# A change to a kernel

A Trainium2 kernel in raw Bass. Each change is traced through the code before it is run; then its result is given, and at the end why.

## The inputs

From the reference program:

~~~python
D_MODEL = 1024
BATCH = 1
SEQ = 256
DEPTH = 2
HEAD_DIM = 64
D_MIX = D_MODEL
SSM_WIDTH = D_MIX // 4
SSM_CH = 16
SSM_GROUPS = SSM_WIDTH // SSM_CH
SSM_STATE = 64
ATTN_HEADS = (D_MIX - SSM_WIDTH) // (2 * HEAD_DIM)
MLA_HEADS = ATTN_HEADS
MLA_NOPE = HEAD_DIM
MLA_ROPE = HEAD_DIM // 2
MLA_V = HEAD_DIM
MLA_Q_RANK = 192
MLA_KV_RANK = 128
NSA_HEADS = ATTN_HEADS
NSA_KV_HEADS = 2
NSA_REP = NSA_HEADS // NSA_KV_HEADS
NSA_DIM = HEAD_DIM
CMP_BLOCK = 32
CMP_STRIDE = 16
SEL_BLOCK = 64
SEL_TOPN = 8
WINDOW = 256
REL_BUCKETS = 32
REL_MAX_DIST = 128
XATTN_HEADS = 4
XATTN_DIM = D_MODEL // XATTN_HEADS
MEM_TOKENS = 256
FF_DENSE = 2816
N_EXPERTS = 8
TOP_K = 2
FF_EXPERT = 3584
Q_BLOCK = 128
ROPE_THETA = 10000.0
EPS = 1e-6
NEG_INF = -1e30
FORCE = 1e9
N_DENSE = (DEPTH + 1) // 2
N_MOE = DEPTH // 2
MLA_WIDTH = MLA_HEADS * MLA_V
NSA_WIDTH = NSA_HEADS * NSA_DIM
IN_COLS = sum(IN_SPLITS)
kernel_name = "hymba_s5_mla_nsa_moe_trunk"
~~~

The reference program's inputs, by name, type and shape:

~~~text
x: float32 [1, 256, 1024]
mem: float32 [1, 256, 1024]
w_in: float32 [2, 1024, 1778]
w_out: float32 [2, 1024, 1024]
mix_norm: float32 [2, 1024]
out_norm: float32 [2, 1024]
ssm_a_re: float32 [2, 16, 64]
ssm_a_im: float32 [2, 16, 64]
ssm_b_re: float32 [2, 16, 64, 16]
ssm_b_im: float32 [2, 16, 64, 16]
ssm_c_re: float32 [2, 16, 16, 64]
ssm_c_im: float32 [2, 16, 16, 64]
ssm_d: float32 [2, 256]
ssm_log_dt: float32 [2, 16]
ssm_w_glu: float32 [2, 256, 256]
mla_q_norm: float32 [2, 192]
mla_w_uq: float32 [2, 192, 576]
mla_kv_norm: float32 [2, 128]
mla_w_ukv: float32 [2, 128, 768]
nsa_cmp_pe: float32 [2, 2, 32, 64]
nsa_cmp_w1: float32 [2, 2, 2048, 64]
nsa_cmp_w2: float32 [2, 2, 64, 64]
rel_bias: float32 [32, 6]
xattn_norm: float32 [2, 1024]
mem_norm: float32 [2, 1024]
xattn_wq: float32 [2, 1024, 1024]
xattn_wkv: float32 [2, 1024, 2048]
xattn_wo: float32 [2, 1024, 1024]
ffn_norm: float32 [2, 1024]
dense_w_gate: float32 [1, 1024, 2816]
dense_w_up: float32 [1, 1024, 2816]
dense_w_down: float32 [1, 2816, 1024]
moe_router: float32 [1, 1024, 8]
moe_w_gate: float32 [1, 8, 1024, 3584]
moe_w_up: float32 [1, 8, 1024, 3584]
moe_w_down: float32 [1, 8, 3584, 1024]
final_norm: float32 [1024]
~~~

## The kernel

This version passes the check below. Parts that the changes do not touch are left out, as marked.

~~~python
import math
from contextlib import ExitStack
import concourse.bass as bass
from concourse import mybir
import numpy as np
ALU = mybir.AluOpType
ACT = mybir.ActivationFunctionType
AX = mybir.AxisListType
F32 = mybir.dt.float32
F32R = mybir.dt.float32r
U32 = mybir.dt.uint32
I32 = mybir.dt.int32
P = 128
D = 1024
KD = D // P
T = 256
TT = T // P
# ... lines 18 to 25 left out
XH = 4
# ... lines 27 to 33 left out
RING = 6
SLOT = 2048
COMMON = 27
DENSE_CHUNKS = 3 * DENSE_PIECES
MOE_CHUNKS = 3 * MOE_PIECES
LAYER_CHUNKS = COMMON + DENSE_CHUNKS
assert LAYER_CHUNKS % RING == 0 and MOE_CHUNKS % RING == 0
CHUNKS = LAYER_CHUNKS + COMMON + NE * MOE_CHUNKS
MOE_FIRST = LAYER_CHUNKS + COMMON
# ... lines 43 to 49 left out
C_MIX, C_OUT, C_XN, C_MEM, C_FFN = 0, 8, 16, 24, 32
# ... lines 51 to 60 left out
JOBS = []
def _job(name, eng, chunk=None):
    JOBS.append((name, eng, chunk))
for _i in range(4):
    _job(f"hT{_i}", "dve")
for _i, (_n, _e) in enumerate((("u", "act"), ("zA", "act"), ("zB", "act"), ("q0", "dve"), ("q1", "dve"))):
# ... lines 67 to 81 left out
for _i in range(LEAD):
    _job(f"s{_i}", "dve")
for _i in range(HEADS):
    if _i + LEAD < HEADS:
        _job(f"s{_i + LEAD}", "dve")
    if _i in MEMK:
        _job(f"mk{MEMK[_i]}", "act", 7 + MEMK[_i])
    if _i in STATES:
# ... lines 90 to 95 left out
for _i in range(2):
# ... lines 97 to 99 left out
for _i in range(2, 4):
    _job(f"yT{_i}", "dve")
for _i in range(2):
    _job(f"wo{_i}_0", "dve")
# ... lines 104 to 113 stand in the diff
        _job(f"xp{_i + 1}", "dve")
    _job(f"xo{_i}", "dve")
# ... lines 116 to 123 stand in the diff
PLAIN = [j[0] for j in JOBS if j[2] is None]
INDEX_STEPS = 18
# ... lines 126 to 137 left out
def trunk(nc, x, mem, weights, lparams, consts, onehot, relb, fgain, out, scratch, routed, expert_out, mem_cols):
    with ExitStack() as ctx:
# ... lines 140 to 145 left out
        def sem(name):
            return ctx.enter_context(nc.semaphore(name))
        ring = sb("ring", [P, RING, SLOT])
        attn = sb("attn", [P, 3 * SLOT])
        h = sb("h", [P, TT, D])
        row = sb("row", [P, TT, D])
        col = sb("col", [P, KD, T])
# ... lines 153 to 172 left out
        small = sb("small", [P, 512])
# ... lines 174 to 184 left out
        upper = over("upper", [P, 3, SLOT], "attn")
        lower = over("lower", [P, RING, SLOT], "ring")
        colu = over("colu", [P, KD, T], "xv")
        coll = over("coll", [P, KD, T], "xk")
        xeu = [over("xeu0", [P, KD, P], "xk"), over("xeu1", [P, KD, P], "col")]
        xel = [over("xel0", [P, KD, P], "g"), over("xel1", [P, KD, P], "col", KD * P)]
        htu = over("htu", [P, 2, 512], "big", 1024)
        htl = over("htl", [P, 2, 512], "pt")
        colr = over("colr", [P, KD, T], "col")
        memr = over("memr", [P, KD, T], "memraw")
        xor = over("xor", [P, KD, T], "big", KD * T)
# ... lines 196 to 205 left out
        ident = cs("ident")
# ... lines 207 to 209 left out
        half = cs("half")
        cols = lpv("cols")
# ... lines 212 to 232 left out
        w1f = lpv("w1")
# ... lines 234 to 240 left out
        xq = big[:, 0, :, :]
        xo = big[:, 1, :, :]
        ss = small[:, 0:8]
        rstd = small[:, 8:16]
# ... lines 245 to 255 left out
        ssh = small[:, 436:440]
        xsc = small[:, 440:442]
        banks = [ctx.enter_context(nc.psum_tensor(f"bank{i}", [P, 512], F32)) for i in range(8)]
        ob = [banks[5], banks[6]]
        yb = banks[7]
        landed = [sem(f"landed{i}") for i in range(RING)]
        weights_used = sem("weights_used")
# ... lines 263 to 276 left out
        act_drained = lsem("act_drained")
        dve_drained = lsem("dve_drained")
# ... lines 279 to 282 left out
        ss_ready = lsem("ss_ready")
        rstd_ready = lsem("rstd_ready")
        z_ready = lsem("z_ready")
        scan_ready = lsem("scan_ready")
        ar1 = sem("ar1")
# ... lines 288 to 290 left out
        row_ready = lsem("row_ready")
# ... lines 292 to 309 left out
        gu_done = sem("gu_done")
# ... lines 311 to 318 stand in the diff
        hT_done = sem("hT_done")
        ffn_added = sem("ffn_added")
# ... lines 321 to 324 left out
        moe = [ExpertPass(moe_sems, i) for i in range(2)]
# ... lines 326 to 334 left out
        def bank(name):
            return banks[index(name) % ROT]
        def wait_free(eng, l, name):
# ... lines 338 to 340 left out
            old, by, _ = JOBS[n]
            eng.wait_ge(act_drained[l] if by == "act" else dve_drained[l], DRAINS[by].index(old) + 1)
        def wait_tile(eng, l, name):
            c = JOBS[index(name)][2]
            if c is None:
                eng.wait_ge(mm_done[l], PLAIN.index(name) + 1)
            else:
                eng.wait_ge(weights_used, l * LAYER_CHUNKS + RING + c + 1)
        def wait_drained(eng, l, name):
            by = JOBS[index(name)][1]
            eng.wait_ge(act_drained[l] if by == "act" else dve_drained[l], DRAINS[by].index(name) + 1)
        def kv_group(i):
            return (i % NH) // 3
        def f32(ap):
            return ap.bitcast(F32)
        def split_product(pe, to, x_up, x_lo, w_up, w_lo, start, stop):
            pe.matmul(to, x_up, w_up, start=start, stop=False, skip_group_check=True)
            pe.matmul(to, x_up, w_lo, start=False, stop=False, skip_group_check=True)
            return pe.matmul(to, x_lo, w_up, start=False, stop=stop, skip_group_check=True)
# ... lines 360 to 365 left out
        def layer_chunk_upper(act, l, c):
            act.wait_ge(landed[c % RING], 16 * (LAYER_CHUNKS // RING * l + c // RING + 1))
            if c >= 2:
# ... lines 369 to 405 stand in the diff
                        ins.then_inc(gu_done, 1)
                ins.then_inc(weights_used, 1)
            def turn(i, n):
                pe.wait_ge(hid_done, TT * n + TT)
# ... lines 410 to 428 stand in the diff
                part(i + 1, 0, n + 1)
# ... lines 430 to 437 stand in the diff
            with pe.Fori(1, (DENSE_PIECES - 1) // 2) as r:
# ... lines 439 to 443 left out
            pe.wait_ge(weights_used, RING + LAYER_CHUNKS)
        lg = bigf[:, 3072:3088].rearrange("p (t e) -> p t e", t=TT)
# ... lines 446 to 451 left out
        wd = bigf[:, 3168:3176]
        router = cs("router")
# ... lines 454 to 463 stand in the diff
            pe.matmul(banks[6][:, 0:8], before, sel[:, 0, :], start=True, stop=True)
            pe.matmul(banks[6][:, 8:16], before, sel[:, 1, :], start=True, stop=False)
            pe.matmul(banks[6][:, 8:16], ones, sel[:, 0, :], start=False, stop=True)
            pe.matmul(banks[6][:, 16:24], ones, sel[:, 0, :], start=True, stop=False)
            pe.matmul(banks[6][:, 16:24], ones, sel[:, 1, :], start=False, stop=True).then_inc(route_pe, 1)
            pe.wait_ge(route, 2)
# ... lines 470 to 483 left out
        N = MOE_PIECES
# ... lines 485 to 491 stand in the diff
                    w = slice(k * 512, (k + 1) * 512)
                    kk = 4 * half + k
                    ins = split_product(pe, banks[i % 2][:, :], xeu[buf][:, kk, :], xel[buf][:, kk, :], up[:, w], lo[:, w],
                                        half == 0 and k == 0, half == 1 and k == 3)
                ins.then_inc(used, 1)
# ... lines 497 to 501 left out
            def down(i, g, start=False, stop=False, final=False):
                up, lo = operands(3 * i + 2 if final else 3 * i + 4, 3 * g + (3 if final else 5))
                pe.wait_ge(m["ht"], m.at("ht", g + 1))
                for f in range(2):
                    x = slice(f * P, (f + 1) * P)
                    for nn in range(2):
                        w = slice(f * 1024 + nn * 512, f * 1024 + (nn + 1) * 512)
                        ins = split_product(pe, banks[3 + nn][:, :], htu[:, i % 2, x], htl[:, i % 2, x], up[:, w], lo[:, w],
# ... lines 510 to 515 stand in the diff
                        ins = pe.matmul(banks[5 + k // 4][:, (k % 4) * P:(k % 4 + 1) * P], row[:, t, k * P:(k + 1) * P], oh[:, t, :],
# ... lines 517 to 562 left out
            gather_first()
# ... lines 564 to 570 stand in the diff
                    ins = split_product(pe, banks[0][:, :], xeu[0][:, kk, :], xel[0][:, kk, :], up[:, w], lo[:, w],
                                        half == 0 and k == 0, half == 1 and k == 3)
                ins.then_inc(used, 1)
# ... lines 574 to 576 left out
            expert(NE - 2, 0, NE // 2)
# ... lines 578 to 589 stand in the diff
                    else:
# ... lines 591 to 602 stand in the diff
                silu(i + 1, n + 1)
# ... lines 604 to 611 stand in the diff
            up(4)
            step(0, 0)
            step(1, 1)
            with act.Fori(1, (DENSE_PIECES - 1) // 2 - 1) as r:
                step(0, 2 * r, r)
                step(1, 2 * r + 1, r)
            step(DENSE_PIECES - 3, DENSE_PIECES - 3)
            step(DENSE_PIECES - 2, DENSE_PIECES - 2, chunks=1)
            copy_units(DENSE_PIECES - 1, DENSE_PIECES - 1)
        def moe_act(act, m, used, base, land, first, features):
# ... lines 622 to 628 stand in the diff
            def copy_units(i, g):
                act.wait_ge(m["htr"], m.at("htr", g + 1))
                act.activation(htu[:, i % 2, 0:256], banks[2][:, 0:256], ACT.Copy).then_inc(m["ht_up"], 1)
            def copy_onehot():
                act.wait_ge(m["oh_t"], m.at("oh_t", 1))
                act.activation(ohT, banks[7][:, 0:256], ACT.Copy).then_inc(m["oh"], 1)
            def gathered(e, buf):
                act.wait_ge(m["gathered"], m.at("gathered", e + 1))
                for k in range(KD):
                    act.activation(xeu[buf][:, k, :], banks[5 + k // 4][:, (k % 4) * P:(k % 4 + 1) * P], ACT.Copy,
                                   scale=cols[:, C_FFN + k:C_FFN + k + 1]).then_inc(m["xe_up"], 1)
            def expert_rows(e, chunks):
                act.wait_ge(used, base + chunks)
# ... lines 642 to 653 left out
            def expert(e, buf, more=True):
# ... lines 655 to 664 left out
                else:
                    copy_onehot()
                    step(0, e, N - 2, c=3 * (N - 2) + 5, chunks=1)
# ... lines 668 to 673 stand in the diff
            up(2, 0)
# ... lines 675 to 678 left out
            with act.Fori(0, NE // 2 - 1) as pair:
                expert(2 * pair, 0)
# ... lines 681 to 687 stand in the diff
                for t in range(TT):
# ... lines 689 to 698 stand in the diff
                product(i + 1, n + 1)
# ... lines 700 to 712 stand in the diff
            low(4)
# ... lines 714 to 721 left out
            for c in range(2):
                layer_chunk_lower(dve, 1, c)
            dve.wait_ge(weights_used, RING + LAYER_CHUNKS)
# ... lines 725 to 731 stand in the diff
                n[0] += 1
# ... lines 733 to 739 stand in the diff
                    link(dve.max_index(idx[:, :], eight[:, 0:8], lg[:, t, :]))
                    if choice is oh1:
# ... lines 742 to 753 left out
            link(dve.tensor_copy(cnt, banks[6][:, 16:24]))
# ... lines 755 to 760 stand in the diff
            link(dve.tensor_scalar(wd[:, 2:4], wd[:, 0:2], 1.0, None, ALU.add))
            link(dve.reciprocal(wd[:, 2:4], wd[:, 2:4]))
# ... lines 763 to 766 left out
        def moe_dve(dve, m, tile, first, routing):
# ... lines 768 to 772 left out
            def gathered(e, buf):
                for k in range(KD):
                    if k % 4 == 0:
                        dve.wait_ge(m["xe_up"], m.at("xe_up", KD * e + k + 4))
# ... lines 777 to 779 left out
            def low(c, e, n=0):
                lower_part(dve, first, c, m["upper"], m.at("upper", MOE_CHUNKS * e + c + 1 + n), m["split"])
# ... lines 782 to 823 left out
            def add_last():
                dve.wait_ge(m["merged"], m.at("merged", 4))
                for t in range(TT):
                    for nn in range(2):
                        q = 2 * t + nn
                        dve.wait_ge(m["scat"], m.at("scat", q + 1))
                        hs = h[:, t, nn * 512:(nn + 1) * 512]
# ... lines 831 to 839 stand in the diff
            low(3, 0)
            low(4, 0)
# ... lines 842 to 848 left out
        def moe_pool(pool, m, tile):
            places = cs("iota")[:, tile * P:(tile + 1) * P]
            n = [0]
            def link(ins):
                n[0] += 1
                ins.then_inc(m["index"], 1)
                pool.wait_ge(m["index"], m.at("index", n[0]))
# ... lines 856 to 861 stand in the diff
            pool.tensor_tensor(choice[:, :, 1, :], sel, oh1, ALU.subtract)
# ... lines 863 to 944 left out
        def _(pe):
# ... lines 946 to 958 left out
            def transpose_rows(stage, src=row, tiles=range(4)):
                for i in tiles:
                    for t in range(TT):
                        turn_blocks(stage, src, (i,), t)
# ... lines 963 to 965 left out
            def features_out(name, c, x_up, x_lo, stage=None):
                up, lo = split_chunk(c)
                wait_free(pe, l, name)
                for m in range(2):
                    for k in range(KD):
                        if stage and m == 0 and k % 2 == 0:
                            wait_drained(pe, l, f"{stage}T{k // 2}")
                        w = slice(k * 256 + m * P, k * 256 + (m + 1) * P)
                        ins = split_product(pe, bank(name)[:, m * T:(m + 1) * T], up[:, w], lo[:, w],
                                            x_up[:, k, :], x_lo[:, k, :], k == 0, k == KD - 1)
                finish(name, ins)
# ... lines 977 to 1026 left out
            for l in range(L):
# ... lines 1028 to 1218 left out
                pe.wait_ge(row_ready[l], 4)
# ... lines 1220 to 1226 left out
                tokens_out("wo1", 17, colr, xor, (0,))
                wait_drained(pe, l, "wo0_1")
# ... lines 1229 to 1237 stand in the diff
                        for m in range(2):
# ... lines 1239 to 1244 stand in the diff
                    for kt in range(2):
                        for t in range(TT):
# ... lines 1247 to 1250 left out
                for i in range(XH):
# ... lines 1252 to 1255 left out
                    for m in range(2):
                        for kt in range(2):
                            a = i * 256 + m * P
# ... lines 1259 to 1275 stand in the diff
            with pe.If(v == 1):
                moe_pe(pe, moe[1], weights_used, CHUNKS)
# ... lines 1278 to 1280 left out
        def _(act):
            A = act.activation
            seq = [0]
            def link(ins):
                seq[0] += 1
                ins.then_inc(act_seq, 1)
                act.wait_ge(act_seq, seq[0])
            def drained(ins):
                ins.then_inc(act_drained[l], 1)
# ... lines 1290 to 1303 stand in the diff
                    for k in range(2):
                        kk = 2 * i + k
                        ins = A(to[:, kk, :], bank(f"{stage}T{i}")[:, k * T:(k + 1) * T], ACT.Copy,
                                scale=cols[:, gain + kk:gain + kk + 1])
                    ins.then_inc(tr_upper[l], 1)
            act.wait_ge(p_pool, 1)
            for t in range(TT):
                A(row[:, t, :], row[:, t, :], ACT.Copy, scale=rstd[:, 6 + t:7 + t]).then_inc(p_act, 1)
            for i in range(4):
# ... lines 1313 to 1315 left out
                A(memraw[:, 2 * i:2 * i + 2, :], banks[i][:, :], ACT.Copy).then_inc(p_act, 1)
            for l in range(L):
# ... lines 1318 to 1324 left out
                A(par[:, 0, :], cols[:, C_LDT:C_LDT + 8], ACT.Exp).then_inc(trig_ready[l], 1)
# ... lines 1326 to 1417 left out
                def memory_values(m, t):
                    wait_tile(act, l, f"mv{m}_{t}")
                    drained(A(xv[:, t, m * 512:(m + 1) * 512], bank(f"mv{m}_{t}")[:, :], ACT.Copy))
                wait_tile(act, l, "gl")
                drained(A(pt[:, 0, :], bank("gl")[:, :], ACT.Tanh, scale=0.5))
                layer_chunk_upper(act, l, MEM_VALUES + 2)
                memory_values(0, 0)
                act.wait_ge(rstd_ready[l], 3)
                for s, (a, n) in enumerate(((0, 256), (256, 384), (640, 384))):
                    ins = A(row[:, 0, a:a + n], row[:, 0, a:a + n], ACT.Copy, scale=rstd[:, 2 * s:2 * s + 1])
                ins.then_inc(row_ready[l], 1)
# ... lines 1429 to 1438 left out
                transposes_upper(l, "x", C_XN, (0, 1))
# ... lines 1440 to 1451 stand in the diff
                    for t in range(TT):
# ... lines 1453 to 1477 stand in the diff
                moe_act(act, moe[1], weights_used, RING + CHUNKS, landed, CHUNKS, lambda: None)
# ... lines 1479 to 1481 left out
            for t in range(TT):
                A(row[:, t, :], h[:, t, :], ACT.Copy, scale=rstd[:, t:t + 1]).then_inc(f_act, 1)
        @block.vector
        def _(dve):
            seq = [0]
            def link(ins):
                seq[0] += 1
                ins.then_inc(dve_seq, 1)
                dve.wait_ge(dve_seq, seq[0])
            def drained(ins):
                ins.then_inc(dve_drained[l], 1)
            def settled(name):
                dve.wait_ge(dve_drained[l], DRAINS["dve"].index(name) + 1)
            def tt(out, a, b, op):
                return dve.tensor_tensor(out, a, b, op)
            def squares(src, junk, to):
                return dve.tensor_tensor_reduce(junk, src, src, 1.0, 0.0, ALU.mult, ALU.add, to)
            def mean_eps(a, n, width):
                return dve.tensor_scalar(ss[:, a:a + n], ss[:, a:a + n], 1.0 / width, EPS, ALU.mult, ALU.add)
            def transposes_lower(stage, to, gain, n, tiles=range(4), up=colr):
                for i in tiles:
                    dve.wait_ge(tr_upper[l], n + i + 1)
                    for k in range(2):
                        kk = 2 * i + k
                        ins = dve.scalar_tensor_tensor(to[:, kk, :], bank(f"{stage}T{i}")[:, k * T:(k + 1) * T],
                                                       cols[:, gain + kk:gain + kk + 1], f32(up[:, kk, :]),
                                                       ALU.mult, ALU.subtract)
                    drained(ins)
# ... lines 1510 to 1516 left out
            def scale_rows(n):
                dve.wait_ge(rstd_ready[l], n)
                dve.tensor_scalar(row[:, 1, :], h[:, 1, :], rstd[:, 1:2], None, ALU.mult).then_inc(row_ready[l], 1)
# ... lines 1520 to 1537 left out
            for l in range(L):
# ... lines 1539 to 1769 left out
                mean_eps(2, 4, 384).then_inc(ss_ready[l], 1)
                layer_chunk_lower(dve, l, MEM_VALUES + 2)
                dve.wait_ge(rstd_ready[l], 3)
                for s, (a, n) in enumerate(((0, 256), (256, 384), (640, 384))):
                    ins = dve.tensor_scalar(row[:, 1, a:a + n], row[:, 1, a:a + n], rstd[:, 2 * s + 1:2 * s + 2], None, ALU.mult)
                ins.then_inc(row_ready[l], 1)
                layer_chunk_lower(dve, l, MEM_VALUES + 3)
                layer_chunk_lower(dve, l, 15)
                def add_half(stage, n, t):
                    wait_tile(dve, l, f"{stage}{n}_{t}")
                    hs = h[:, t, n * 512:(n + 1) * 512]
                    drained(tt(hs, hs, bank(f"{stage}{n}_{t}")[:, :], ALU.add))
                def half_squares(stage, n, t):
                    settled(f"{stage}{n}_{t}")
                    hs = h[:, t, n * 512:(n + 1) * 512]
                    return squares(hs, w1f[:, t * D + n * 512:t * D + (n + 1) * 512], ssh[:, 2 * n + t:2 * n + t + 1])
# ... lines 1786 to 1804 stand in the diff
                layer_chunk_lower(dve, l, 17)
# ... lines 1806 to 1817 left out
                row_mean()
# ... lines 1819 to 1827 stand in the diff
                    dve.scalar_tensor_tensor(xnm[:, 2 * i:2 * i + 2], xmx[:, 2 * i:2 * i + 2], -1.0, xsc,
                                             ALU.mult, ALU.mult).then_inc(xmax_ready[l], 1)
                def over_sums(i):
                    wait_drained(dve, l, f"xs{i}")
                    link(dve.reciprocal(xri[:, 2 * i:2 * i + 2], xsum[:, 2 * i:2 * i + 2]))
                    for t in range(TT):
                        p = xprob[:, i % 3, t * T:(t + 1) * T]
                        ins = dve.tensor_scalar(p, p, xri[:, 2 * i + t:2 * i + t + 1], None, ALU.mult)
                    ins.then_inc(xprob_ready[l], 1)
                def probabilities_drain(i):
                    wait_tile(dve, l, f"xp{i}")
# ... lines 1839 to 1846 stand in the diff
                    if i + 1 < XH:
                        probabilities_drain(i + 1)
                    if i == 0:
                        layer_chunk_lower(dve, l, 24)
# ... lines 1851 to 1862 stand in the diff
                moe_dve(dve, moe[1], 1, CHUNKS, lambda: None)
            with dve.Else():
                dve.nop()
            for t in range(TT):
                squares(h[:, t, :], bigf[:, t * D:(t + 1) * D], ss[:, t:t + 1]).then_inc(f_dve, 1)
            dve.wait_ge(f_dve, 2)
            mean_eps(0, 2, D).then_inc(f_dve, 1)
            dve.wait_ge(fg_landed, 16)
            for t in range(TT):
                dve.wait_ge(f_act, t + 1)
                tt(row[:, t, :], row[:, t, :], fg, ALU.mult).then_inc(final_ready, 1)
        @block.gpsimd
        def _(pool):
            seq = [0]
            def link(ins):
                seq[0] += 1
                ins.then_inc(pool_seq, 1)
                pool.wait_ge(pool_seq, seq[0])
            def tt(out, a, b, op):
                return pool.tensor_tensor(out, a, b, op)
# ... lines 1883 to 1889 left out
            for l in range(L):
# ... lines 1891 to 1909 left out
                pool.wait_ge(ss_ready[l], 2)
# ... lines 1911 to 1922 left out
                pool.wait_ge(ss_ready[l], 3)
                power(0, 6, rstd_ready[l])
                pool.wait_ge(ss_ready[l], 4)
                power(0, 2, rstd_ready[l])
                pool.wait_ge(ss_ready[l], 5)
# ... lines 1928 to 1933 stand in the diff
                    pool.memset(gz, 0.0).then_inc(p_pool, 1)
                    pool.wait_ge(p_pool, 2)
                    pool.dma_start(routed[0:NE * P, :].rearrange("(e p) n -> p e n", p=P),
                                   gz.unsqueeze(1).broadcast_to([P, NE, D])).then_inc(zeroed, 16)
# ... lines 1938 to 1940 left out
                else:
                    pool.dma_start(fg, fgain.broadcast_to([P, D])).then_inc(fg_landed, 16)
# ... lines 1943 to 2010 left out
        for now, after in zip(flat, flat[1:]):
# ... lines 2012 to 2113 left out
~~~

## The check

Each version is built for the chip and then run in the instruction-level simulator with its race detector on. The run must end, and the outputs must be finite and agree with the reference within bounds. A version can fail by a data race, a semaphore race, a deadlock, NaN or inf, wrong values, a read of memory that it has not written, or a refusal by the build. The simulator fills memory that was never written with NaN and refuses most reads of bytes that still belong to an earlier tile. The race detector takes semaphore waits and drains, with what follows from them, as order. Queue order serves between TensorE's matmuls and transposes, except in the row-tile case below; on another engine it does not order a compute instruction's write after an earlier compute instruction's read, whatever the distance. It also counts as data races, when nothing orders them, two engines on one PSUM bank and 32-partition quadrant, reads included; two matmuls from different row tiles of one tiling mode into one bank and quadrant; and two Pool instructions in which different Q7 cores both read or both write the same 16 partitions, the cores being counted from each operand's start partition. A wait on an engine's compute instruction covers its earlier compute instructions. Most reads of SBUF or PSUM bytes last written under another tensor's name are refused, padding included.

## Change 1, to the kernel above

~~~diff
--- before.py
+++ after.py
@@ -104,10 +104,11 @@
     _job(f"wo{_i}_1", "dve", 16 + 2 * _i)
     for _k in range(2):
         _job(f"xT{2 * _i + _k}", "dve")
-for _i in range(4):
+for _i in range(XH):
     _job(f"xq{_i}", "act", 19 + _i)
-for _i in range(XH):
-    _job(f"xs{_i}", "act")
+    if _i:
+        _job(f"xs{_i - 1}", "act")
+_job(f"xs{XH - 1}", "act")
 _job("xp0", "dve")
 for _i in range(XH):
     if _i + 1 < XH:
@@ -116,8 +117,8 @@
 for _i in range(2):
     _job(f"xw{_i}_0", "dve")
     _job(f"xw{_i}_1", "dve", 24 + 2 * _i)
-for _i in range(4):
-    _job(f"fT{_i}", "act")
+    for _k in range(2):
+        _job(f"fT{2 * _i + _k}", "dve")
 NAMES = [j[0] for j in JOBS]
 assert len(set(NAMES)) == len(NAMES)
 DRAINS = {e: [j[0] for j in JOBS if j[1] == e] for e in ("act", "dve")}
@@ -311,8 +312,6 @@
         upper_done = sem("upper_done")
         split_done = sem("split_done")
         units_upper = sem("units_upper")
-        col_up = sem("col_up")
-        col_split = sem("col_split")
         silu_done = sem("silu_done")
         hid_done = sem("hid_done")
         hT_tr = sem("hT_tr")
@@ -369,37 +368,41 @@
                 before = c - 1 if c == MEM_FIRST else c - 2
                 act.wait_ge(weights_used, l * LAYER_CHUNKS + RING + before + 1)
             elif l:
-                act.wait_ge(weights_used, RING + LAYER_CHUNKS - 2)
+                act.wait_ge(weights_used, RING + LAYER_CHUNKS - 2 + c)
             act.activation(upper_slot(c), ring[:, c % RING, :], ACT.Copy).then_inc(wt_upper[l], 1)
         def layer_chunk_lower(dve, l, c):
             dve.wait_ge(wt_upper[l], c + 1)
             dve.tensor_tensor(lower[:, c % RING, :], ring[:, c % RING, :], f32(upper_slot(c)), ALU.subtract).then_inc(wt_split[l], 1)
         hr = bigf[:, 0:1024].rearrange("p (b t n) -> p b t n", b=2, t=TT)
         gs = bigf[:, 2048:3072].rearrange("p (b t n) -> p b t n", b=2, t=TT)
+        def third(q):
+            return (q + 2) % 3
         def upper_part(act, land, first, c, turns, used, base, done):
             q = first + c
             act.wait_ge(land[q % RING], 16 * (q // RING + 1 + turns))
             if base is not None:
                 act.wait_ge(used, base)
-            act.activation(upper[:, q % 3, :], ring[:, q % RING, :], ACT.Copy).then_inc(done, 1)
+            act.activation(upper[:, third(q), :], ring[:, q % RING, :], ACT.Copy).then_inc(done, 1)
         def lower_part(dve, first, c, up, count, done):
             q = first + c
             dve.wait_ge(up, count)
-            dve.tensor_tensor(lower[:, q % RING, :], ring[:, q % RING, :], f32(upper[:, q % 3, :]), ALU.subtract).then_inc(done, 1)
-        def dense_pe(pe):
+            dve.tensor_tensor(lower[:, q % RING, :], ring[:, q % RING, :], f32(upper[:, third(q), :]), ALU.subtract).then_inc(done, 1)
+        def dense_pe(pe, last_rows, last_columns):
             f0 = COMMON
             def part(i, half, n):
                 c = half if i == 0 and n is None else 3 * i - 1 + half
                 q = f0 + c
                 pe.wait_ge(split_done, c + 1 if n is None else 3 * n + half)
-                up, lo = upper[:, q % 3, :], lower[:, q % RING, :]
+                up, lo = upper[:, third(q), :], lower[:, q % RING, :]
                 for t in range(TT):
                     if half == 0 and n is not None:
                         pe.wait_ge(hid_done, TT * (n - 1) + t + 1)
+                    if half == 0 and n is None and t == 1:
+                        last_rows()
                     for k in range(4):
                         x = slice(t * P, (t + 1) * P)
                         kk = 4 * half + k
-                        ins = split_product(pe, banks[t][:, :], colu[:, kk, x], coll[:, kk, x],
+                        ins = split_product(pe, banks[5 + t][:, :], colu[:, kk, x], coll[:, kk, x],
                                             up[:, k * 512:(k + 1) * 512], lo[:, k * 512:(k + 1) * 512],
                                             half == 0 and k == 0, half == 1 and k == 3)
                     if half == 1 and t == 0:
@@ -410,19 +413,19 @@
                 for f in range(2):
                     for t in range(TT):
                         c = f * T + t * P
-                        ins = pe.transpose(banks[2][:, c:c + P], hr[:, i % 2, t, f * P:(f + 1) * P], ident)
+                        ins = pe.transpose(banks[7][:, c:c + P], hr[:, i % 2, t, f * P:(f + 1) * P], ident)
                 ins.then_inc(hT_tr, 1)
             def down(i, n, start=False, last=False):
                 q = f0 + (3 * i + 2 if last else 3 * i + 4)
                 pe.wait_ge(split_done, 3 * n + (3 if last else 5))
                 pe.wait_ge(hT_done, n + 1)
-                up, lo = upper[:, q % 3, :], lower[:, q % RING, :]
+                up, lo = upper[:, third(q), :], lower[:, q % RING, :]
                 for f in range(2):
                     for t in range(TT):
                         x = slice(f * T + t * P, f * T + (t + 1) * P)
                         for nn in range(2):
                             w = slice(f * 1024 + nn * 512, f * 1024 + (nn + 1) * 512)
-                            ins = split_product(pe, banks[3 + 2 * t + nn][:, :], htu[:, i % 2, x], htl[:, i % 2, x],
+                            ins = split_product(pe, banks[2 * t + nn][:, :], htu[:, i % 2, x], htl[:, i % 2, x],
                                                 up[:, w], lo[:, w], start and f == 0, last and f == 1)
                 ins.then_inc(weights_used, 1)
             def step(i, n, start=False):
@@ -430,8 +433,8 @@
                 turn(i, n)
                 part(i + 1, 1, n + 1)
                 down(i, n, start)
-            pe.wait_ge(col_split, 4)
             part(0, 0, None)
+            last_columns()
             part(0, 1, None)
             step(0, 0, True)
             step(1, 1)
@@ -454,10 +457,14 @@
         iota8 = cs("iota8")
         before = cs("before")
         ones = cs("ones")
-        def route_on_pe(pe):
-            for t in range(TT):
-                for k in range(KD):
-                    ins = pe.matmul(banks[7][:, t * 8:(t + 1) * 8], col[:, k, t * P:(t + 1) * P], router[:, k * 8:(k + 1) * 8],
+        def route_on_pe(pe, last_rows, last_columns):
+            for k in range(KD):
+                if k == KD // 4:
+                    last_rows()
+                if k == KD // 2:
+                    last_columns()
+                for t in range(TT):
+                    ins = pe.matmul(banks[(7, 5)[t]][:, 0:8], col[:, k, t * P:(t + 1) * P], router[:, k * 8:(k + 1) * 8],
                                     start=(k == 0), stop=(k == KD - 1))
             ins.then_inc(route_pe, 1)
             pe.wait_ge(route, 1)
@@ -485,7 +492,7 @@
         def moe_pe(pe, m, used, first):
             def operands(c, count):
                 pe.wait_ge(m["split"], m.at("split", count))
-                return upper[:, (first + c) % 3, :], lower[:, (first + c) % RING, :]
+                return upper[:, third(first + c), :], lower[:, (first + c) % RING, :]
             def part(i, half, buf, count):
                 up, lo = operands(3 * i - 1 + half, count)
                 for k in range(4):
@@ -510,6 +517,7 @@
                                             start and f == 0, stop and f == 1)
                 ins.then_inc(used, 1)
             def gather_first():
+                pe.wait_ge(row_ready[1], 6)
                 pe.wait_ge(m["onehot"], m.at("onehot", 1))
                 for k in range(KD):
                     for t in range(TT):
@@ -564,7 +572,7 @@
             pe.wait_ge(m["xe"], m.at("xe", 1))
             for half in range(2):
                 pe.wait_ge(m["split"], m.at("split", half + 1))
-                up, lo = upper[:, (first + half) % 3, :], lower[:, (first + half) % RING, :]
+                up, lo = upper[:, third(first + half), :], lower[:, (first + half) % RING, :]
                 for k in range(4):
                     w = slice(k * 512, (k + 1) * 512)
                     kk = 4 * half + k
@@ -578,12 +586,16 @@
             expert(NE - 1, 1)
             scatter_last()
             pe.wait_ge(m["added"], m.at("added", 4))
-        def dense_act(act, features):
+        def dense_act(act, first_features, last_features):
             def up(c, r=0):
                 first = c < 3 and isinstance(r, int)
-                upper_part(act, landed, COMMON, c, r, weights_used, RING + COMMON if first else RING + COMMON + c - 2 + 6 * r,
-                           upper_done)
+                if first and c == 0:
+                    wait_tile(act, 0, "xp3")
+                upper_part(act, landed, COMMON, c, r, weights_used,
+                           (None if c == 0 else RING + COMMON) if first else RING + COMMON + c - 2 + 6 * r, upper_done)
             def silu(i, n):
+                if isinstance(n, int) and n == 0:
+                    act.wait_ge(rstd_ready[0], 5)
                 for t in range(TT):
                     if t == 0:
                         act.wait_ge(gu_done, n + 1)
@@ -591,12 +603,13 @@
                         act.wait_ge(weights_used, RING + COMMON + (2 if isinstance(n, int) and n == 0 else 3 * n + 1))
                     if not (isinstance(n, int) and n == 0):
                         act.wait_ge(hid_done, TT * (n - 1) + t + 1)
-                    act.activation(gs[:, i % 2, t, :], banks[t][:, 0:256], ACT.Silu).then_inc(silu_done, 1)
+                    act.activation(gs[:, i % 2, t, :], banks[5 + t][:, 0:256], ACT.Silu,
+                                   scale=rstd[:, t:t + 1]).then_inc(silu_done, 1)
             def copy_units(i, n):
                 act.wait_ge(hT_tr, n + 1)
                 if not (isinstance(n, int) and n < 2):
                     act.wait_ge(weights_used, RING + COMMON + 3 * n - 1)
-                act.activation(htu[:, i % 2, :], banks[2][:, :], ACT.Copy).then_inc(units_upper, 1)
+                act.activation(htu[:, i % 2, :], banks[7][:, :], ACT.Copy).then_inc(units_upper, 1)
             def step(i, n, r=0, chunks=3):
                 copy_units(i, n)
                 up(3 * i + 5, r)
@@ -604,8 +617,9 @@
                 for c in range(1, chunks):
                     up(3 * i + 5 + c, r)
             up(0)
+            first_features()
             up(1)
-            features()
+            last_features()
             up(2)
             silu(0, 0)
             up(3)
@@ -622,7 +636,8 @@
             def up(c, e, r=0):
                 free = base + MOE_CHUNKS * e + c - 2 + 6 * r
                 upper_part(act, land, first, c, e * (MOE_CHUNKS // RING) + r, used,
-                           base if isinstance(e, int) and isinstance(r, int) and e == 0 and c < 3 else free, m["upper"])
+                           (None if c == 0 else base) if isinstance(e, int) and isinstance(r, int) and e == 0 and c < 3 else free,
+                           m["upper"])
             def silu(i, g):
                 act.wait_ge(used, base + (2 if isinstance(g, int) and g == 0 else 3 * g + 1))
                 act.activation(gs[:, i % 2, 0, :], banks[i % 2][:, 0:256], ACT.Silu).then_inc(m["silu"], 1)
@@ -668,6 +683,10 @@
                     copy_units(1, N * e + N - 1)
                     expert_rows(e, MOE_CHUNKS * e + MOE_CHUNKS)
             act.sem_inc(m["y"], 1)
+            if first == MOE_FIRST:
+                wait_tile(act, 1, "xp3")
+            else:
+                act.wait_ge(used, base)
             up(0, 0)
             up(1, 0)
             features()
@@ -681,7 +700,7 @@
                 expert(2 * pair + 1, 1)
             expert(NE - 2, 0)
             expert(NE - 1, 1, more=False)
-        def dense_dve(dve):
+        def dense_dve(dve, last_half):
             def low(c, n=0):
                 lower_part(dve, COMMON, c, upper_done, c + 1 + n, split_done)
             def product(i, n):
@@ -689,10 +708,11 @@
                     dve.wait_ge(silu_done, TT * n + t + 1)
                     if t == 0 and not (isinstance(n, int) and n < 2):
                         dve.wait_ge(hT_tr, n - 1)
-                    dve.tensor_tensor(hr[:, i % 2, t, :], gs[:, i % 2, t, :], banks[t][:, 256:512], ALU.mult).then_inc(hid_done, 1)
+                    dve.scalar_tensor_tensor(hr[:, i % 2, t, :], banks[5 + t][:, 256:512], rstd[:, t:t + 1], gs[:, i % 2, t, :],
+                                             ALU.mult, ALU.mult).then_inc(hid_done, 1)
             def units(i, n):
                 dve.wait_ge(units_upper, n + 1)
-                dve.tensor_tensor(htl[:, i % 2, :], banks[2][:, :], f32(htu[:, i % 2, :]), ALU.subtract).then_inc(hT_done, 1)
+                dve.tensor_tensor(htl[:, i % 2, :], banks[7][:, :], f32(htu[:, i % 2, :]), ALU.subtract).then_inc(hT_done, 1)
             def step(i, n, r=0, chunks=3):
                 units(i, n)
                 low(3 * i + 5, 6 * r)
@@ -700,13 +720,7 @@
                 for c in range(1, chunks):
                     low(3 * i + 5 + c, 6 * r)
             low(0)
-            low(1)
-            for k in range(4):
-                x, u, w = (y[:, 2 * k:2 * k + 2, :] for y in (col, colu, coll))
-                dve.wait_ge(act_drained[0], len(DRAINS["act"]) - 3 + k)
-                dve.tensor_copy(u, x).then_inc(col_up, 1)
-                dve.wait_ge(col_up, k + 1)
-                dve.tensor_tensor(w, x, f32(u), ALU.subtract).then_inc(col_split, 1)
+            last_half(low)
             low(2)
             product(0, 0)
             low(3)
@@ -725,7 +739,7 @@
             for t in range(TT):
                 for n in range(2):
                     hs = h[:, t, n * 512:(n + 1) * 512]
-                    dve.tensor_tensor(hs, hs, banks[3 + 2 * t + n][:, :], ALU.add).then_inc(ffn_added, 1)
+                    dve.tensor_tensor(hs, hs, banks[2 * t + n][:, :], ALU.add).then_inc(ffn_added, 1)
         def route_on_dve(dve):
             n = [0]
             def link(ins):
@@ -733,7 +747,8 @@
                 ins.then_inc(ar1, 1)
                 dve.wait_ge(ar1, n[0])
             dve.wait_ge(route_pe, 1)
-            link(dve.tensor_copy(lg, banks[7][:, 0:16].rearrange("p (t e) -> p t e", t=TT)))
+            for t in range(TT):
+                link(dve.tensor_copy(lg[:, t, :], banks[(7, 5)[t]][:, 0:8]))
             for t in range(TT):
                 for choice in (oh1, sel):
                     link(dve.max(eight[:, 0:8], lg[:, t, :]))
@@ -755,6 +770,8 @@
             dve.tensor_copy(eight[:, 9:10], cnt[:, 0:1]).then_inc(route, 1)
             link(dve.tensor_reduce(eight[:, 10:11], cnt, AX.X, ALU.max))
             dve.tensor_scalar(flag[0:1, 0:1], eight[0:1, 10:11], float(P) + 0.5, None, ALU.is_gt).then_inc(flag_ready, 1)
+            dve.wait_ge(rstd_ready[1], 5)
+            link(dve.tensor_tensor(wd[:, 0:2], wd[:, 0:2], rstd[:, 0:2], ALU.mult))
             dve.wait_ge(flag_ready, 1)
             dve.tensor_copy(eight[:, 11:12], eight[:, 10:11]).then_inc(route, 1)
             dve.wait_ge(route, 4)
@@ -831,9 +848,9 @@
                         dve.scalar_tensor_tensor(hs, banks[(5, 6, 7, 2)[q]][:, :], comb[:, t, NE - 1:NE], hs,
                                                  ALU.mult, ALU.add).then_inc(m["added"], 1)
             low(0, 0)
-            low(1, 0)
             routing()
             onehot_first()
+            low(1, 0)
             low(2, 0)
             gathered(0, 0)
             product(0, 0)
@@ -856,6 +873,7 @@
             def load(e):
                 pool.dma_start(xr[:, e % 2, :], routed[e * P:(e + 1) * P, :]).then_inc(m[f"rows{e % 2}"], 16)
             pool.sem_inc(m["ye_free"], 1)
+            pool.wait_ge(row_ready[1], 6)
             pool.wait_ge(m["onehot"], m.at("onehot", 1))
             pool.tensor_scalar(over8, rank, float(P) - 0.5, None, ALU.is_lt if tile else ALU.is_ge)
             pool.tensor_copy(choice[:, :, 0, :], oh1)
@@ -1229,9 +1247,7 @@
                 transpose_rows("x", h, (0, 1))
                 tokens_out("wo1", 17, colr, xor, (1,))
                 first_query()
-                for i in range(1, XH):
-                    features_out(f"xq{i}", 19 + i, colr, xor)
-                for i in range(XH):
+                def memory_scores(i):
                     wait_drained(pe, l, f"xq{i}")
                     wait_free(pe, l, f"xs{i}")
                     for t in range(TT):
@@ -1239,6 +1255,11 @@
                             ins = mm(bank(f"xs{i}")[:, t * T:(t + 1) * T], xq[:, 2 * i + m, t * P:(t + 1) * P], xk[:, 2 * i + m, :],
                                      start=(m == 0), stop=(m == 1))
                     finish(f"xs{i}", ins)
+                for i in range(1, XH):
+                    features_out(f"xq{i}", 19 + i, colr, xor)
+                    if i:
+                        memory_scores(i - 1)
+                memory_scores(XH - 1)
                 def turn_probabilities(i):
                     pe.wait_ge(xprob_ready[l], i + 1)
                     wait_free(pe, l, f"xp{i}")
@@ -1259,17 +1280,26 @@
                             ins = mm(bank(f"xo{i}")[:, m * T:(m + 1) * T], xv[:, kt, a:a + P], pt[:, i % 2, kt * T:(kt + 1) * T],
                                      start=(kt == 0), stop=(kt == 1))
                     finish(f"xo{i}", ins)
+                wait_drained(pe, l, "xo1")
+                tokens_out("xw0", 23, xor, colr, (0,))
                 wait_drained(pe, l, "xo3")
-                tokens_out("xw0", 23, xor, colr)
-                tokens_out("xw1", 25, xor, colr)
-                pe.wait_ge(row_ready[l], 6)
-                transpose_rows("f")
-                pe.wait_ge(act_drained[l], len(DRAINS["act"]))
-                pe.wait_ge(dve_drained[l], len(DRAINS["dve"]))
+                tokens_out("xw0", 23, xor, colr, (1,))
+                tokens_out("xw1", 25, xor, colr, (0,))
+                wait_drained(pe, l, "xw0_1")
+                transpose_rows("f", h, (0, 1))
+                tokens_out("xw1", 25, xor, colr, (1,))
+                def last_rows():
+                    wait_drained(pe, l, "xw1_1")
+                    transpose_rows("f", h, (2, 3))
+                def last_columns():
+                    pe.wait_ge(act_drained[l], len(DRAINS["act"]))
+                    pe.wait_ge(dve_drained[l], len(DRAINS["dve"]))
                 if l == 0:
-                    dense_pe(pe)
+                    wait_drained(pe, l, "fT1")
+                    dense_pe(pe, last_rows, last_columns)
                 else:
-                    route_on_pe(pe)
+                    wait_drained(pe, l, "fT1")
+                    route_on_pe(pe, last_rows, last_columns)
                     moe_pe(pe, moe[0], weights_used, MOE_FIRST)
             pe.wait_ge(flag_again, 1)
             v = pe.value_load(flag[0:1, 0:1], min_val=0, max_val=1)
@@ -1290,14 +1320,6 @@
             def scale_rows(n):
                 act.wait_ge(rstd_ready[l], n)
                 A(row[:, 0, :], h[:, 0, :], ACT.Copy, scale=rstd[:, 0:1]).then_inc(row_ready[l], 1)
-            def drain_transposes(l, stage, gain):
-                for i in range(4):
-                    wait_tile(act, l, f"{stage}T{i}")
-                    b = bank(f"{stage}T{i}")
-                    for k in range(2):
-                        kk = 2 * i + k
-                        ins = A(col[:, kk, :], b[:, k * T:(k + 1) * T], ACT.Copy, scale=cols[:, gain + kk:gain + kk + 1])
-                    drained(ins)
             def transposes_upper(l, stage, gain, tiles=range(4), to=colr):
                 for i in tiles:
                     wait_tile(act, l, f"{stage}T{i}")
@@ -1440,12 +1462,7 @@
                 layer_chunk_upper(act, l, 19)
                 layer_chunk_upper(act, l, 20)
                 transposes_upper(l, "x", C_XN, (2, 3))
-                for i in range(XH):
-                    wait_tile(act, l, f"xq{i}")
-                    drained(A(xq[:, 2 * i:2 * i + 2, :], bank(f"xq{i}")[:, :], ACT.Copy))
-                    if i < 3:
-                        layer_chunk_upper(act, l, 21 + i)
-                for i in range(XH):
+                def softmax(i):
                     act.wait_ge(xmax_ready[l], i + 1)
                     if i == 3:
                         wait_tile(act, l, "xp0")
@@ -1453,25 +1470,36 @@
                         ins = A(xprob[:, i % 3, t * T:(t + 1) * T], bank(f"xs{i}")[:, t * T:(t + 1) * T], ACT.Exp,
                                 bias=xnm[:, 2 * i + t:2 * i + t + 1], scale=xsc[:, t:t + 1], accum_out=xsum[:, 2 * i + t:2 * i + t + 1])
                     drained(ins)
+                for i in range(XH):
+                    wait_tile(act, l, f"xq{i}")
+                    drained(A(xq[:, 2 * i:2 * i + 2, :], bank(f"xq{i}")[:, :], ACT.Copy))
+                    if i < 3:
+                        layer_chunk_upper(act, l, 21 + i)
+                    if i:
+                        softmax(i - 1)
+                softmax(XH - 1)
                 layer_chunk_upper(act, l, 24)
                 for i in range(XH):
                     wait_tile(act, l, f"xo{i}")
                     A(xor[:, 2 * i:2 * i + 2, :], bank(f"xo{i}")[:, :], ACT.Copy).then_inc(tr_upper[l], 1)
                 layer_chunk_upper(act, l, 25)
                 layer_chunk_upper(act, l, 26)
-                def features():
-                    scale_rows(5)
-                    drain_transposes(l, "f", C_FFN)
-                def features_and_weights():
-                    features()
+                def first_features():
+                    transposes_upper(l, "f", C_FFN, (0, 1), colu)
+                def last_features():
+                    transposes_upper(l, "f", C_FFN, (2, 3), colu)
+                def rows_and_weights():
+                    act.wait_ge(rstd_ready[l], 5)
+                    for t in range(TT):
+                        A(row[:, t, :], h[:, t, :], ACT.Copy, scale=rstd[:, t:t + 1]).then_inc(row_ready[l], 1)
                     act.wait_ge(route, 3)
                     A(wd[:, 0:2], wd[:, 0:2], ACT.Exp).then_inc(route, 1)
                 if l == 0:
-                    dense_act(act, features)
+                    dense_act(act, first_features, last_features)
                     layer_chunk_upper(act, 1, 0)
                     layer_chunk_upper(act, 1, 1)
                 else:
-                    moe_act(act, moe[0], weights_used, RING + MOE_FIRST, landed, MOE_FIRST, features_and_weights)
+                    moe_act(act, moe[0], weights_used, RING + MOE_FIRST, landed, MOE_FIRST, rows_and_weights)
             act.wait_ge(flag_again, 1)
             v = act.value_load(flag[0:1, 0:1], min_val=0, max_val=1)
             with act.If(v == 1):
@@ -1786,19 +1814,6 @@
                 def row_mean():
                     link(tt(ss[:, 0:2], ssh[:, 0:2], ssh[:, 2:4], ALU.add))
                     mean_eps(0, 2, D).then_inc(ss_ready[l], 1)
-                def add_to_h(stage, chunks):
-                    for n in range(2):
-                        for c in chunks[n]:
-                            layer_chunk_lower(dve, l, c)
-                        for t in range(TT):
-                            wait_tile(dve, l, f"{stage}{n}_{t}")
-                            hs = h[:, t, n * 512:(n + 1) * 512]
-                            drained(tt(hs, hs, bank(f"{stage}{n}_{t}")[:, :], ALU.add))
-                            settled(f"{stage}{n}_{t}")
-                            ins = squares(hs, w1f[:, t * D + n * 512:t * D + (n + 1) * 512], ssh[:, 2 * n + t:2 * n + t + 1])
-                    link(ins)
-                    link(tt(ss[:, 0:2], ssh[:, 0:2], ssh[:, 2:4], ALU.add))
-                    mean_eps(0, 2, D).then_inc(ss_ready[l], 1)
                 transposes_lower("y", xor, C_OUT, 4, (0, 1))
                 layer_chunk_lower(dve, l, 16)
                 transposes_lower("y", xor, C_OUT, 4, (2, 3))
@@ -1819,9 +1834,8 @@
                 layer_chunk_lower(dve, l, 20)
                 dve.wait_ge(rstd_ready[l], 4)
                 link(dve.tensor_scalar(xsc, rstd[:, 0:2], 0.0625, None, ALU.mult))
-                for c in (21, 22, 23):
-                    layer_chunk_lower(dve, l, c)
-                for i in range(XH):
+                layer_chunk_lower(dve, l, 21)
+                def memory_max(i):
                     wait_tile(dve, l, f"xs{i}")
                     link(dve.tensor_reduce(xmx[:, 2 * i:2 * i + 2], bank(f"xs{i}")[:, :].rearrange("p (t n) -> p t n", t=2),
                                            AX.X, ALU.max))
@@ -1839,8 +1853,15 @@
                     if i >= 2:
                         wait_tile(dve, l, f"xo{i - 2}")
                     drained(dve.tensor_copy(pt[:, i % 2, :], bank(f"xp{i}")[:, :]))
-                for i in range(3):
-                    over_sums(i)
+                memory_max(0)
+                layer_chunk_lower(dve, l, 22)
+                memory_max(1)
+                layer_chunk_lower(dve, l, 23)
+                over_sums(0)
+                memory_max(2)
+                over_sums(1)
+                memory_max(3)
+                over_sums(2)
                 probabilities_drain(0)
                 over_sums(3)
                 for i in range(XH):
@@ -1851,12 +1872,39 @@
                     dve.wait_ge(tr_upper[l], 12 + i + 1)
                     drained(dve.tensor_tensor(colr[:, 2 * i:2 * i + 2, :].rearrange("p k n -> p (k n)"), bank(f"xo{i}")[:, :],
                                               f32(xor[:, 2 * i:2 * i + 2, :]).rearrange("p k n -> p (k n)"), ALU.subtract))
-                add_to_h("xw", ((25,), (26,)))
-                scale_rows(5)
+                layer_chunk_lower(dve, l, 25)
+                for t in range(TT):
+                    add_half("xw", 0, t)
+                for t in range(TT):
+                    half_squares("xw", 0, t)
+                layer_chunk_lower(dve, l, 26)
+                def feature_columns(tiles):
+                    if l == 0:
+                        transposes_lower("f", coll, C_FFN, 16, tiles, colu)
+                        return
+                    for i in tiles:
+                        wait_tile(dve, l, f"fT{i}")
+                        for k in range(2):
+                            kk = 2 * i + k
+                            ins = dve.tensor_scalar(col[:, kk, :], bank(f"fT{i}")[:, k * T:(k + 1) * T],
+                                                    cols[:, C_FFN + kk:C_FFN + kk + 1], None, ALU.mult)
+                        drained(ins)
+                def last_half(low):
+                    feature_columns((0, 1))
+                    add_half("xw", 1, 0)
+                    half_squares("xw", 1, 0)
+                    add_half("xw", 1, 1)
+                    low(1)
+                    feature_columns((2, 3))
+                    link(half_squares("xw", 1, 1))
+                    row_mean()
+                def routing():
+                    last_half(lambda c: None)
+                    route_on_dve(dve)
                 if l == 0:
-                    dense_dve(dve)
+                    dense_dve(dve, last_half)
                 else:
-                    moe_dve(dve, moe[0], 0, MOE_FIRST, lambda: route_on_dve(dve))
+                    moe_dve(dve, moe[0], 0, MOE_FIRST, routing)
             dve.sem_inc(flag_again, 1)
             v = dve.value_load(flag[0:1, 0:1], min_val=0, max_val=1)
             with dve.If(v == 1):
@@ -1928,6 +1976,7 @@
                 power(0, 2, rstd_ready[l])
                 if l == 0:
                     pool.wait_ge(act_drained[l], len(DRAINS["act"]))
+                    pool.wait_ge(dve_drained[l], len(DRAINS["dve"]))
                     pool.dma_start(lp[:, :], lparams[1]).then_inc(next_lp_landed, 16)
                     pool.dma_start(memrawf, mem_cols).then_inc(mem_back, 16)
                     gz = g[:, :, :, :].rearrange("p a b n -> p (a b n)")
~~~

### Trace

1. The diff in order.
   - JOBS: `xs{i-1}` follows `xq{i}`. `fT` jobs move to DVE, two after each `xw` pair.
   - Semaphores `col_up` and `col_split` go. The layer 1 wait for chunks 0 and 1 gains `+ c`.
   - `third(q) = (q + 2) % 3` picks the expert and dense upper slot.
   - Dense: gate/up in banks 5 and 6, transposes in 7, down sums in 0 to 3. Router: banks 7 and 5.
   - `rstd` moves out of the features into Silu's scale, the product and `wd`.
   - Rows are scaled by ACT only, in layer 1. PE and Pool wait `row_ready[1] >= 6`.
   - PE, ACT and DVE interleave scores, `xw` halves and `fT` transposes of `h`. Pool adds a `dve_drained` wait.

2. Job order against PE order. JOBS gives xq0, xq1, xs0, xq2, xs1, xq3, xs2, xs3. PE issues `first_query()`, then xq1 and scores 0, xq2 and scores 1, xq3 and scores 2, then scores 3. The orders agree, so `PLAIN.index` fits `mm_done`. The tail is xw0_0, xw0_1, fT0, fT1, xw1_0, xw1_1, fT2, fT3. The last argument of `tokens_out` selects a contraction half: `wait_drained(pe, l, "xo1")` precedes `(0,)` and xo3 precedes `(1,)`. Outputs therefore finish in the second half, which again fits.

3. Could the score interleave lock? `ROT` is left out; banks 5 to 7 being `ob` and `yb` suggests 5. Then xs3 needs xs0 drained, meaning `softmax(0)`. ACT runs xq0, upper 21, xq1, upper 22, softmax 0, xq2, upper 23, softmax 1, xq3, softmax 2, softmax 3. DVE runs lower 21, max 0, lower 22, max 1, lower 23, sums 0, max 2, sums 1, max 3, sums 2. Softmax 0 needs max 0, which needs xs0, which needs xq0 drained and is issued after xq1. Lower 23 needs upper 23, after softmax 0 and xq2, and chunk 21 is split by then. Softmax 3 reuses probability slot 0 and waits xp0, whose input `over_sums(0)` needs only softmax 0. No cycle.

4. `xw` and features in layer 0. PE does xw1 half 0, waits xw0_1, transposes columns 0 to 511 of `h`, does xw1 half 1, waits fT1, then enters `part(0, 0, None)`. DVE has done low(0) by then. At t = 1 `last_rows` waits xw1_1. DVE adds xw1_0 and xw1_1 before `low(1)`. `low(1)` needs `up(1)`, which needs `weights_used >= RING + COMMON`, reached by xw1 half 1, issued already. ACT runs `up(0)`, fT0/1, `up(1)`, fT2/3. Then DVE drains fT2/3 and `last_columns` passes. No cycle. Gate banks 5 and 6 are separate from a rotation of five, so the interposed transposes clear no bits of the open group.

5. Are `colr` bytes overwritten while xw1 half 1 reads them? In layer 1 DVE writes `col[:, 0:4, :]` after fT0/1. PE's remaining matmuls read `colr` for k = 4 to 7. Half 0's reads of k = 0 to 3 were issued before fT0, and the Trainium skill's tensor page says matmuls start and end in program order. The writes of k = 4 to 7 wait fT2 and fT3, issued after half 1. In layer 0 the targets `colu` and `coll` overlay `xv` and `xk`, whose last PE readers precede fT0. Distinct or ordered in every case.

6. Counts. `tr_upper` stands at 12 before xo and 16 after, so `transposes_lower("f", coll, C_FFN, 16, ...)` waits 17 to 20, matching ACT's four increments. `row_ready[1]` is 4 earlier (`pe.wait_ge(row_ready[l], 4)`); ACT's two row copies bring 6. Layer 0 no longer raises 5 and 6, and its wait is removed with them.

7. Upper slots. Chunk 27 gives `third` = 2; 28 gives 0; 29 gives 1. The same holds for `MOE_FIRST` and `CHUNKS`, both multiples of 3. `up(0)` skips the base wait but waits xp3, the last PE read of `xprob`. Chunk 3 returns to slot 2 with a wait for one dense chunk used. Where `upper_slot(c)` points is left out.

8. Layer 1's early uppers. The last dense chunks LC-3, LC-2, LC-1 now lie in slots 2, 0, 1. Chunk 0 waits LC-3 used, chunk 1 waits LC-2 used. Also, ACT's last `copy_units` waits a transpose issued after the down product of LC-2. Only slot 1, held by LC-1, would be uncovered. The old wait for both chunks was LC-3, the last reader of `colu`/`coll` and of old slot 0; the added `+ c` is exactly the shift of slot 0 from LC-3 to LC-2. That fits chunk 0 outside `attn` and chunk 1 in slot 0, though the deciding lines are omitted. Some doubt remains.

9. Deferred normalisation. Transposing raw `h` leaves a positive factor per token. Silu gets `scale=rstd`, the product multiplies by `rstd` once more on the up half: both factors restored. ACT waits `rstd_ready[0] >= 5` before the first Silu; DVE's read follows `silu_done`. The router's order per token is unchanged by a positive factor, and `wd` is multiplied by `rstd` before Exp, with `link` before the `route` increment. Gathered rows come from scaled `row` with the same gain.

10. `lp` reload. `half_squares("xw", 1, 1)` writes junk into `w1f`, inside `lp`, after fT3 is drained, so the new `dve_drained` wait does not cover it. Pool first waits `ss_ready[0] >= 5`, incremented after the `link` of that instruction. ACT's gain reads precede `tr_upper`, which precedes DVE's drain. Covered.

11. Statistics. `ssh` 0 to 3 are written before the link, which covers earlier DVE work. `rstd` is rewritten only after `ss_ready` 5; the `xsc` read was linked earlier.

12. Router. Columns k = 0 to 3 are read after fT1 drained, k = 4 on after `last_columns`. Banks 7 and 5 carry one group each. DVE copies both before `onehot_first`, and `gather_first` waits for that before reusing bank 5. ACT's rows need `rstd_ready[1]` 5, raised after DVE's `row_mean`, which precedes routing: no cycle. `low(1, 0)` moved later remains the second split.

13. Forecast: no printed line yields a fault. The riskiest access is the early write of `upper` slot 2 together with layer 1's chunk 0 and 1 uppers; `wait_tile(act, 0, "xp3")` and the `+ c` wait close it. The kernel should pass.

Verdict before the run: it passes the check (chance of passing: 82 in 100).

### Result

The version passed the check. It also gave the right result on a Trainium2 chip.

## Why change 1 passed

A near version failed with a data race:

~~~text
RaceCondition: Single-core race (core 0)
READ(small) without proper synchronization with prior op WRITE(small) which is Pool instruction #186, but this READ is only synchronized with Pool instructions through #185.
Prior Instruction I-12026 :  PL TensorTensor wait:S[ss_ready_1]>=5 out=[dt.float32@small_set+8:[[512, 128], [1, 2]]] in=[dt.float32@small_set:[[512, 128], [1, 2]], dt.float32@cst_set+976:[[1048, 128], [0, 2]]] op=AluOpType.pow  update:S[rstd_ready_1]++1
Current Instruction I-10479 : DVE TensorTensor out=[dt.float32@big_set+3168:[[4096, 128], [1, 2]]] in=[dt.float32@big_set+3168:[[4096, 128], [1, 2]], dt.float32@small_set+8:[[512, 128], [1, 2]]] op=AluOpType.mult  update:S[ar1]++1
~~~

From that version to this one:

~~~diff
--- before.py
+++ after.py
@@ -771,4 +771,5 @@
             link(dve.tensor_reduce(eight[:, 10:11], cnt, AX.X, ALU.max))
             dve.tensor_scalar(flag[0:1, 0:1], eight[0:1, 10:11], float(P) + 0.5, None, ALU.is_gt).then_inc(flag_ready, 1)
+            dve.wait_ge(rstd_ready[1], 5)
             link(dve.tensor_tensor(wd[:, 0:2], wd[:, 0:2], rstd[:, 0:2], ALU.mult))
             dve.wait_ge(flag_ready, 1)
~~~

Moving the row scale out of the features makes layer 1's DVE read the final `rstd` at a new place: `wd[:, 0:2]` is multiplied by `rstd[:, 0:2]` inside `route_on_dve`. Pool computes that value in `power(0, 2, rstd_ready[l])` after `ss_ready[l]` reaches 5. DVE raises that count itself in `row_mean()`, but raising a request does not order its answer.

The change also drops DVE's `scale_rows(5)`, whose `dve.wait_ge(rstd_ready[l], n)` ordered that engine behind this Pool write. The added `dve.wait_ge(rstd_ready[1], 5)`, directly before the multiply, restores the order.

The near version differs only by that line. Its message pairs the DVE mult reading `small_set+8` with the Pool pow that waits for `ss_ready_1` at 5 and writes those bytes, instruction #186. DVE was synchronized with Pool only through #185.

The wait cannot lock on DVE's own request, since `last_half` runs `row_mean()` before `route_on_dve(dve)`. The deciding rule comes from the message: a read needs synchronization with the engine that wrote the bytes. The skill's overview supports it, as engines synchronize only through semaphores. In layer 0, `product` reads `rstd` after `silu_done`, and ACT reached that after `act.wait_ge(rstd_ready[0], 5)`.

The trace in hindsight. The forecast was right. The reasons have a gap at the deciding place. Step 9 closes the layer 1 multiply with "`link` before the `route` increment", which orders its output for ACT, not its read of Pool's result. Of `rstd`, step 11 treats only the rewrite against earlier readers, and step 12 notes ACT's need for count 5 but not DVE's. The DVE wait is never quoted, and step 13 puts the greatest risk in the `upper` slots instead.

Step 3's rotation of five was a guess; step 4 leans on it. Step 8 rested on the omitted placement of `upper_slot`. The pass settles that doubt for the checker, and the correct chip result adds one run.

To carry over. When a scale factor computed on another engine is applied later and the old scaling step is removed, check every new reader for a wait on that factor's final count. Having itself signalled the producer's input does not order the reader after the producer's output.
